# A change to a kernel

A Trainium2 kernel in raw Bass. Each change is traced through the code before it is run; then its result is given, and at the end why.

## The inputs

From the reference program:

~~~python
D_MODEL = 1024
BATCH = 1
SEQ = 256
DEPTH = 2
N_HEADS = 16
HEAD_DIM = D_MODEL // N_HEADS
CONV_WIDTH = 31
D_FF = ((8 * D_MODEL // 3) + 127) // 128 * 128
N_EXPERTS = 8
TOP_K = 2
Q_BLOCK = 128
EPS = 1e-6
N_A_LAYERS = (DEPTH + 1) // 2
N_B_LAYERS = DEPTH - N_A_LAYERS
N_DENSE = (DEPTH + 1) // 2
N_MOE = DEPTH // 2
FORGET_BIAS_MEAN = 2.0
DEPTH_2 = 1
HEAD_DIM_2 = 64
MIX_WIDTH = D_MODEL
ATT_HEADS = 8
GDN_HEADS = 8
ATT_WIDTH = ATT_HEADS * HEAD_DIM_2
GDN_WIDTH = GDN_HEADS * HEAD_DIM_2
MOBA_BLOCK = 256
MOBA_TOPK = 3
MOBA_QCHUNK = 32
GDN_CHUNK = 64
CONV_WIDTH_2 = 4
D_FF_2 = 4 * D_MODEL
REL_BUCKETS = 32
REL_MAX_EXACT = 16
REL_MAX_DIST = 128
IN_SIZES = [ATT_WIDTH, ATT_WIDTH, ATT_WIDTH, 3 * GDN_WIDTH, GDN_WIDTH, GDN_HEADS, GDN_HEADS]
IN_COLS = sum(IN_SIZES)
_drawn_inputs = setup_inputs
def setup_inputs(seed=0):
    out = dict(first_inputs(seed))
    for name, value in second_inputs(seed + 1).items():
        if name != "x":
            out[name + "_2"] = value
    return out
def setup_inputs(seed=0):
    import zlib
    import numpy as np
    out = dict(_drawn_inputs(seed))
    spreads = {}
    factors = {}
    for name, (base, spread) in spreads.items():
        noise = np.random.default_rng([zlib.crc32(name.encode()), seed]).standard_normal(out[name].shape)
        drawn = base * np.exp(spread * noise) if base else spread * noise
        out[name] = __import__('jax').numpy.asarray(drawn.astype(out[name].dtype))
    for name, factor in factors.items():
        out[name] = (out[name] * factor).astype(out[name].dtype)
    return out
~~~

## The kernel

This version passes the check below. Parts that the changes do not touch are left out, as marked.

~~~python
from contextlib import ExitStack
import numpy as np
import concourse.bass as bass
from concourse import mybir
F32 = mybir.dt.float32
I32 = mybir.dt.int32
F32R = mybir.dt.float32r
ALU = mybir.AluOpType
ACT = mybir.ActivationFunctionType
AX = mybir.AxisListType.X
P = 128
D = 1024
SEQ = 256
TT = SEQ // P
# ... lines 15 to 17 left out
HEADS = 16
DH = 64
TAPS = 31
FF = 2816
FT = FF // P
# ... lines 23 to 25 left out
CHUNK = 64
TAPS2 = 4
FF2 = 4096
FT2 = FF2 // P
# ... lines 30 to 36 left out
UNIT = 4096
N_WIN, N_WOUT, N_FFN, N_Q, N_KV, N_O = 4, 2, 17, 2, 4, 2
NATIVE = N_WIN + 1
N_PRE = NATIVE + 1 + N_FFN + N_Q + N_KV + N_O
PER_EXPERT = 17
RAW = 3
SPLIT = 3
HALF = UNIT // 2
IN_HALVES = 2 * N_WIN
HALVES = 33
# ... lines 47 to 52 stand in the diff
CONST = {n: i * P for i, n in enumerate(CONST_NAMES)}
LEVEL0 = len(CONST_NAMES) * P
IDENT64 = LEVEL0 + LEVELS * CHUNK
DECAY64 = IDENT64 + CHUNK
CONST["ident"] = DECAY64 + CHUNK
IOTA8 = CONST["ident"] + P
# ... lines 59 to 63 left out
N_CONST = SELECT + EXPERTS
# ... lines 65 to 112 left out
class Banks:
    def __init__(self, full, free):
        self.full, self.free, self.uses, self.at, self.next = full, free, [0] * 8, {}, 0
    def add(self, name):
        b = self.next
        self.at[name] = (b, self.uses[b])
        self.uses[b] += 1
        self.next = (b + 1) % 8
    def add_at(self, name, b):
        self.at[name] = (b, self.uses[b])
        self.uses[b] += 1
# ... lines 124 to 130 left out
def build(nc, dr, out, dbg=None):
    with ExitStack() as ctx:
        def sb(name, cols, dt=F32):
            return ctx.enter_context(nc.sbuf_tensor(name, [P, cols], dt))
        sems = {}
        def S(name):
            if name not in sems:
                sems[name] = ctx.enter_context(nc.semaphore(name))
            return sems[name]
# ... lines 140 to 151 left out
        big, big_r = sb2("big", 8192)
        f1, f1_r = sb2("f1", 2048)
        f2, f2_r = sb2("f2", 2048)
# ... lines 155 to 161 left out
        ss = sb("ss", 16)
# ... lines 163 to 166 left out
        ps = [ctx.enter_context(nc.psum_tensor(f"ps{b}", [P, 512], F32)) for b in range(8)]
        X = x_t[:, :].rearrange("p (t d) -> p t d", t=TT)
# ... lines 169 to 177 left out
        pre = Banks([S(f"full{b}") for b in range(8)], [S(f"free{b}") for b in range(8)])
# ... lines 179 to 210 left out
            pre.add(("cv", i))
        pre.add_at(("cv", CONV_PE[4]), pre.at[("a", DC - 1)][0])
        pre.add(("hk",))
        pre.add(("mu",))
        pre.add(("var",))
# ... lines 216 to 224 stand in the diff
        plan_norm(pre, 2)
        idle = [b for b in range(4) if b != pre.at[("T", 2, 0)][0]]
        pre.add_at(("R", 2), idle[2])
        for n, b in enumerate((idle[0], idle[1], 7, idle[2])):
            pre.add_at(("q", n), b)
        pre.next = pre.at[("T", 2, 0)][0]
# ... lines 231 to 235 left out
        for tt, c, b in ((0, 0, 6), (0, 1, 5), (1, 0, 4), (1, 1, 7)):
            pre.add_at(("wo", tt, c), b)
        pre.next = (pre.next + 4) % 8
# ... lines 239 to 248 left out
        for tt in range(TT):
# ... lines 250 to 256 left out
        for tt in range(TT):
            post.add(("v2", tt))
        post.add(("gT",))
        for tt, j in ((0, 0), (0, 1), (0, 2), (1, 0)):
# ... lines 261 to 265 left out
        for n, tt in (("QT", 0), ("QDT", 0), ("KK", 0), ("QT", 1), ("QDT", 1),
                      ("KK", 1), ("QK", 0), ("C0", 0), ("QK", 1), ("C0", 1)):
# ... lines 268 to 275 left out
        for tt in range(TT):
# ... lines 277 to 287 left out
        for tt in range(TT):
# ... lines 289 to 293 left out
        for tt in range(TT):
            for c in range(2):
                post.add_at(("mlp", tt, c), 4 + 2 * tt + c)
        def opened(pe, B, name):
            b, k = B.at[name]
            if k:
                pe.wait_ge(B.free[b], k)
            return ps[b]
        def closed(B, name, ins):
            ins.then_inc(B.full[B.at[name][0]], 1)
        def filled(eng, B, name):
            b, k = B.at[name]
            eng.wait_ge(B.full[b], k + 1)
            return ps[b]
        def let_go(B, name, ins):
            b, k = B.at[name]
            ins.then_inc(B.free[b], 1)
            return B.free[b], k + 1
# ... lines 312 to 320 left out
                ins.then_inc(self.sem, 1)
            def join(self, back=0):
                if self.n - back > 0:
                    self.eng.wait_ge(self.sem, self.n - back)
        ATH = big_r[:, 0:1024].rearrange("p (b f s) -> p b f s", b=2, f=2)
# ... lines 326 to 335 stand in the diff
        HT1 = Pair(ht_r[:, :], h_r[:, :], "tcs")
        HTQ = Pair(ht_r[:, :], f1_r[:, :])
        HTW = Pair(f1_r[:, :], f3_r[:, :])
        HTK = Pair(f3_r[:, :], h_r[:, :], "tcs")
        MA = Pair(ht_r[:, 0:1024], ht_r[:, 1024:2048])
        MG = Pair(f3_r[:, 1024:2048], f2_r[:, 0:1024])
        UPAD = SEQ + TAPS - 1
        U = big[:, 0:DC * UPAD].rearrange("p (c s) -> p c s", c=DC)
        CV = big[:, DC * UPAD:DC * UPAD + DC * SEQ].rearrange("p (c s) -> p c s", c=DC)
        SQ = f1[:, :].rearrange("p (c s) -> p c s", c=DC)
        CVB = f3[:, 0:1024].rearrange("p (c s) -> p c s", s=SEQ)
        MUV = f2[:, 0:SEQ]
# ... lines 348 to 363 left out
        KT, KTO = (t[:, :].rearrange("p (c s) -> p c s", s=SEQ) for t in (f1, g1))
        HKBS = [t[:, 1024:2048].rearrange("p (h s) -> p h s", s=SEQ) for t in (f1, f3)]
        HTGH = f1_r[:, 0:1024].rearrange("p (c s) -> p c s", s=P)
        HTGL = f1_r[:, 1024:2048].rearrange("p (c s) -> p c s", s=P)
# ... lines 368 to 375 left out
        ATEH = f2_r[:, 0:1024].rearrange("p (b n) -> p b n", b=2)
# ... lines 377 to 395 left out
        QDT = f1[:, 0:1024].rearrange("p (a s) -> p a s", s=SEQ)
# ... lines 397 to 459 left out
        def _(sp):
            ws = dr["ws"]
            first = slice(CONST["ident"], N_CONST)
# ... lines 463 to 486 left out
            for n in range(N_PRE):
# ... lines 488 to 507 left out
                cols = HALF if n == NATIVE + N_FFN else UNIT
                dst = raw[:, k * UNIT:(k + 1) * UNIT]
                sp.dma_start(dst[:, 0:cols], ws[n, :, 0:cols]).then_inc(S(f"ld_w{k}"), 16)
            def expert_units(i, e):
                for h in range(HALVES):
                    last = h - RING if h >= RING else h + (HALVES - 1 - h) // RING * RING - HALVES
# ... lines 514 to 722 left out
                eng.sem_inc(B.free[B.at[("T", u, j)][0]], 1)
# ... lines 724 to 738 left out
                    dve.sem_inc(B.free[B.at[("T", u, j - 1)][0]], 1)
            if final:
                dve.wait_ge(S("ht_lo"), base + 2 * tiles[-1] + 2)
                dve.sem_inc(B.free[B.at[("T", u, tiles[-1])][0]], 1)
# ... lines 743 to 757 left out
        def pay(ins):
            if owed:
                ins.then_inc(S(owed.pop()), 1)
            return ins
# ... lines 762 to 775 left out
                        ins = nc.tensor.transpose(bank[:, o:o + P], src[:, tt, c * P:(c + 1) * P], C("ident"))
# ... lines 777 to 780 left out
        def half_pe(pe, B, u, half):
            pe.wait_ge(S("x_cols"), cols_before[u] + 2 * half + 2)
            for j in (2 * half, 2 * half + 1):
                bank = opened(pe, B, ("T", u, j))
                for c in range(2 * j, 2 * j + 2):
                    for tt in range(TT):
                        o = (c % 2) * SEQ + tt * P
                        ins = pay(nc.tensor.transpose(bank[:, o:o + P], X[:, tt, c * P:(c + 1) * P], C("ident")))
                closed(B, ("T", u, j), ins)
# ... lines 790 to 792 left out
        def add_columns(dve, B, name, c):
            for tt in range(TT):
                bank = filled(dve, B, (name, tt, c))
                dst = X[:, tt, c * 512:(c + 1) * 512]
                s, k = let_go(B, (name, tt, c), nc.vector.tensor_tensor(dst, dst, bank[:, :], ALU.add))
                dve.wait_ge(s, k)
                dve.sem_inc(S("x_cols"), 1)
        def roots_dve(dve, ch, order):
            for tt in range(TT):
                root(dve, ch, tt, order)
            dve.sem_inc(S("r_ready"), 1)
        def rows_dve(dve, ch, u):
            bank = filled(dve, pre, ("R", u))
            ch(nc.vector.tensor_copy(ROWS[u], bank[:, 0:SEQ]))
            if u == 2:
                ch(nc.vector.tensor_scalar(ROWS_Q, ROWS[u], DH ** -0.5, None, ALU.mult))
            dve.sem_inc(pre.free[pre.at[("R", u)][0]], 1)
# ... lines 810 to 818 left out
        def queries_act(act, B, name, n):
            QZ = QZS[1]
            bank = filled(act, B, (name, n))
            for i in range(2):
                src, head = bank[:, i * SEQ:(i + 1) * SEQ], 4 * n + 2 * i
                nc.scalar.activation(QZ[0:DH, head, :], src[0:DH, :], ACT.Copy, scale=DH ** -0.5).then_inc(S("q_ready"), 1)
# ... lines 825 to 828 left out
        def high_pre(act, quarter_of=None):
            h = todo["high_pre"] if quarter_of == 0 else count("high_pre")
            n, part = pre_unit(h)
            k = (n - N_PRE) % RAW
            if h:
                act.wait_ge(S(f"ld_w{k}"), 16 * sum(1 for m in range(n + 1) if (m - N_PRE) % RAW == k))
            else:
                act.wait_ge(S("ld_second" if quarter_of else "ld_first"), 16)
            if h >= SPLIT:
                act.wait_ge(S("p_used"), h - SPLIT + 1)
            dst, src = half_of(wh, pre_slot(h)), half_of(raw, 2 * k + part)
            if quarter_of is None:
                nc.scalar.activation(dst, src, ACT.Copy).then_inc(S("p_high"), 1)
            else:
                nc.scalar.activation(quarter(dst, quarter_of), quarter(src, quarter_of),
                                     ACT.Copy).then_inc(S("p_high" if quarter_of else "p_quarter"), 1)
        def low_pre(dve, quarter_of=None, quarters=0):
            h = todo["low_pre"] if quarter_of == 0 else count("low_pre")
            n, part = pre_unit(h)
            if quarter_of == 0:
                dve.wait_ge(S("p_quarter"), quarters + 1)
            else:
                dve.wait_ge(S("p_high"), h + 1)
            dst, src, high = half_of(wl, pre_slot(h)), half_of(raw, 2 * ((n - N_PRE) % RAW) + part), half_of(wh, pre_slot(h))
            if quarter_of is not None:
                nc.vector.tensor_tensor(quarter(dst, quarter_of), quarter(src, quarter_of), quarter(high, quarter_of).bitcast(F32),
                                        ALU.subtract).then_inc(S("p_split" if quarter_of else "p_quarter"), 1)
                return
            nc.vector.tensor_tensor(dst, src, high.bitcast(F32), ALU.subtract).then_inc(S("p_split"), 1)
        def high_post(act):
# ... lines 859 to 864 left out
                act.wait_ge(S("last_full"), 2)
            nc.scalar.activation(half_of(wh, h % SPLIT), half_of(raw, 2 * (n % RAW) + part), ACT.Copy).then_inc(S("b_high"), 1)
        def low_post(dve):
            h = count("low_post")
            n, part = h // 2, h % 2
# ... lines 870 to 904 stand in the diff
            for s in range(FT2 // 2):
                bank = filled(act, post, ("up", s))
                ins = nc.scalar.activation(SGF[:, s % 2, :], bank[:, :], ACT.Relu)
                let_go(post, ("up", s), ins)
                if todo["high_post"] < 2 * N_POST:
                    high_post(act)
                act.wait_ge(S("m_square"), s + 1)
                nc.scalar.activation(two(ATH[:, s % 2]), PRF[:, s % 2, :], ACT.Copy).then_inc(S("f_ath"), 1)
                if s and todo["high_post"] < 2 * N_POST:
                    high_post(act)
                if s in (2, 3):
                    nc.scalar.activation(f1[:, 0:D], X[:, s - 2, :], ACT.Square, scale=D ** -0.5,
                                         accum_out=ss[:, s - 2:s - 1]).then_inc(S("sumsq"), 1)
        def mlp_dve(dve):
            for s in range(FT2 // 2):
                b, k = post.at[("up", s)]
                dve.wait_ge(post.free[b], k + 1)
# ... lines 922 to 928 stand in the diff
                    low_post(dve)
        def attention_act(act, B, a, heads, base, beside={}):
            PR, PT = PRS[a], PTS[a]
            def heads_out(n):
                bank = filled(act, B, ("OT", n))
                nc.scalar.activation(HTK.hi[:, 2 * n:2 * n + 2], bank[:, :].rearrange("p (c t s) -> p c t s", t=TT, s=P),
                                     ACT.Copy).then_inc(S("o_high"), 1)
            for h in range(heads + 3):
                if 2 <= h <= heads + 1 and (a or h % 2 == 0):
                    bank = filled(act, B, ("PT", a, h - 2))
                    ins = nc.scalar.activation(PT[:, h % 2, :], bank[:, 0:384], ACT.Copy)
# ... lines 940 to 958 left out
        def high_part(act, i, h):
# ... lines 960 to 963 left out
            nc.scalar.activation(half_of(wh, h % SPLIT), ring_half(h % HALVES), ACT.Copy).then_inc(S("high"), 1)
        def low_part(dve, i, h):
            dve.wait_ge(S("high"), i * HALVES + (h + 1))
            nc.vector.tensor_tensor(half_of(wl, h % SPLIT), ring_half(h % HALVES), half_of(wh, h % SPLIT).bitcast(F32),
                                    ALU.subtract).then_inc(S("split"), 1)
        def item_output(act, i, done, c):
            act.wait_ge(S("e_used"), i * HALVES + SPLIT)
            act.wait_ge(S("e_gs"), i + 1)
            nc.scalar.activation(YS[:, c * 512:(c + 1) * 512], ps[4 + c][:, :], ACT.Copy, scale=GS).then_inc(S(done), 1)
        def gathered(t, half):
            return t[:, 4 * half:4 * half + 4, :].rearrange("p c s -> p (c s)")
        def gather_act(act, misc, half, bank=ps[7]):
            act.wait_ge(S("e_misc"), misc)
            nc.scalar.activation(gathered(HTGH, half), bank[:, :], ACT.Copy).then_inc(S("e_hh"), 1)
        def gather_low(dve, n, half, bank=ps[7]):
# ... lines 979 to 981 left out
        def mix_act(act, name):
            for tt in range(TT):
                for c in range(2):
                    bank = filled(act, post, (name, tt, c))
                    at = tt * D + c * 512
                    nc.scalar.activation(ht_t[:, at:at + 512], bank[:, :], ACT.Square, scale=D ** -0.5,
                                         accum_out=ss[:, 8 + 2 * tt + c:9 + 2 * tt + c]).then_inc(S("post_sq"), 1)
                act.wait_ge(S("post_eps"), (name == "mlp") * TT + tt + 1)
                act.wait_ge(S("post_sq"), 2 * TT * (name == "mlp") + 2 * tt + 2)
                nc.scalar.activation(ss[:, 4 + tt:5 + tt], ss[:, 9 + 2 * tt:10 + 2 * tt], ACT.Sqrt,
                                     bias=ss[:, 8 + 2 * tt:9 + 2 * tt]).then_inc(S("post_root"), 1)
# ... lines 993 to 996 left out
        def delta_act(act, ch):
# ... lines 998 to 1004 left out
            def silu(n):
                act.wait_ge(S("g_conv"), n + 1)
                nc.scalar.activation(GF[:, n, :], GF[:, n, :], ACT.Silu).then_inc(S("g_silu"), 1)
# ... lines 1008 to 1049 left out
        def by_pairs_act(act, n, tt):
            bank = filled(act, post, (n, tt))
            dst = {"KT": KTt[:, tt], "QT": QTt[:, tt], "QDT": QDT[:, :, tt * P:(tt + 1) * P]}[n]
# ... lines 1053 to 1091 left out
        def _(act):
# ... lines 1093 to 1218 left out
                def silu(s):
                    w = 512 if s < 5 else 256
                    act.wait_ge(S("e_gu"), i * 11 + (2 * s + 1))
                    nc.scalar.activation(SG[:, s % 2, 0:w], ps[s % 2][:, 0:w], ACT.Silu).then_inc(S("e_silu"), 1)
# ... lines 1223 to 1286 left out
        def attention_dve(dve, ch, B, a, heads, base, beside=None):
# ... lines 1288 to 1435 left out
        def per_head(a, tt=None):
# ... lines 1437 to 1550 left out
        def scan_dve(dve, ch):
# ... lines 1552 to 1620 left out
            for tt in range(TT):
                dve.wait_ge(S("o_sq"), tt + 1)
                ch(nc.vector.tensor_reduce(TMP[0][:, tt, :], by_dim(OSQ[:, tt, :]), AX, ALU.add))
                dve.sem_inc(S("o_ms"), 1)
# ... lines 1625 to 1631 left out
                dve.sem_inc(S("og_ready"), 1)
# ... lines 1633 to 1642 left out
        def _(dve):
# ... lines 1644 to 1651 left out
            def glu(i):
# ... lines 1653 to 1659 left out
                dve.sem_inc(S("glu"), 1)
# ... lines 1661 to 1693 left out
            dve.sem_inc(pre.free[pre.at[("spread",)][0]], 1)
# ... lines 1695 to 1706 left out
            low_pre(dve)
            low_pre(dve)
# ... lines 1709 to 1711 left out
            add_columns(dve, pre, "wout", 0)
            low_pre(dve)
            lows_dve(dve, pre, 1, "ffn0", HT1, (0, 1))
            add_columns(dve, pre, "wout", 1)
            low_pre(dve)
# ... lines 1717 to 1723 stand in the diff
            lows_dve(dve, pre, 2, "mix1", HTQ, (0, 1), final=False)
            add_columns(dve, pre, "ffd", 1)
            low_pre(dve)
            lows_dve(dve, pre, 2, "mix1", HTQ, (2, 3), final=False)
            roots_dve(dve, ch, 2)
            low_pre(dve)
            rows_dve(dve, ch, 2)
            lows_dve(dve, pre, 2, "kv", HTK, range(4), True)
            dve.wait_ge(S("pad"), 5)
            for n in range(4):
                queries_dve(dve, n)
                low_pre(dve)
# ... lines 1736 to 1755 left out
            dve.wait_ge(S("p_split"), todo["low_pre"])
            dve.sem_inc(S("split"), FREE - 2)
            attention_dve(dve, ch, pre, 0, HEADS, 0, lambda h: low_pre(dve, (h - 8) // 2, 2) if h in (8, 10) else None)
            low_pre(dve)
            dve.wait_ge(S("p_split"), todo["low_pre"])
            dve.sem_inc(S("split"), 2)
            low_part(dve, 0, 0)
            for c in range(2):
                for tt in range(TT):
                    bank = filled(dve, pre, ("wo", tt, c))
                    dst = X[:, tt, c * 512:(c + 1) * 512]
                    s, k = let_go(pre, ("wo", tt, c), nc.vector.tensor_tensor(dst, dst, bank[:, :], ALU.add))
                    dve.wait_ge(s, k)
                    if c:
                        dve.sem_inc(S("x_done"), 1)
# ... lines 1771 to 1782 left out
            with dve.Fori(0, n_items) as i:
                def product(s):
                    w = 512 if s < 5 else 256
                    dve.wait_ge(S("e_gu"), i * 11 + min(2 * s + 2, 11))
                    dve.wait_ge(S("e_silu"), i * 6 + (s + 1))
                    up = ps[2 + s % 2][:, 0:w] if s < 5 else ps[1][:, w:2 * w]
                    nc.vector.tensor_tensor(PRD[:, s % 2, 0:w], up, SG[:, s % 2, 0:w],
                                            ALU.mult).then_inc(S("e_prod"), 1)
# ... lines 1791 to 1829 left out
            dve.sem_inc(S("b_split"), 2)
            dve.wait_ge(S("y_in"), 16 * 2 * TT)
            for r in range(4):
                tt, c = r // 2, r % 2
                dve.wait_ge(S("last_full"), r + 2)
                dst = X[:, tt, c * 512:(c + 1) * 512]
                nc.vector.tensor_tensor(dst, dst, ps[r][:, :], ALU.add).then_inc(S("last_added"), 1)
                if c:
                    dve.wait_ge(S("last_added"), r + 1)
                    dve.sem_inc(S("experts_done"), 1)
# ... lines 1840 to 1858 left out
        def _(pe):
            ident = C("ident")
# ... lines 1861 to 1874 left out
            def half_unit_of(B):
                h = count("half_pre" if B is pre else "half_post")
                if B is pre:
                    pe.wait_ge(S("p_split"), h + 1)
                    return half_of(wh, pre_slot(h)), half_of(wl, pre_slot(h))
                pe.wait_ge(S("b_split"), h + 1)
                return half_of(wh, h % SPLIT), half_of(wl, h % SPLIT)
            def half_used(B):
                used("p_used" if B is pre else "b_used")
            def three(bank, xh, xl, h, l, start, stop, skip=False):
                first = nc.tensor.matmul(bank, xh, h, start=start, stop=False, skip_group_check=skip)
                nc.tensor.matmul(bank, xh, l, start=False, stop=False, skip_group_check=skip)
                return first, nc.tensor.matmul(bank, xl, h, start=False, stop=stop, skip_group_check=skip)
            def lows_ready(u, c, g=0):
                pe.wait_ge(S("ht_lo"), split_base[u] + DC * g + c + 1)
            def features(B, name, pair, ready=None):
                h, l = (t.rearrange("p (c n) -> p c n", c=DC) for t in half_unit_of(B))
                bank = opened(pe, B, name)
                for i in range(2):
                    o = bank[:, i * SEQ:(i + 1) * SEQ].rearrange("p (t s) -> p t s", t=TT)
                    for c in range(DC):
                        if ready and i == 0:
                            ready(c)
                        first, ins = three(o, h[:, c, i * P:(i + 1) * P], l[:, c, i * P:(i + 1) * P], pair.hi[:, c], pair.lo[:, c],
                                           c == 0, c == DC - 1)
                        if i == 0 and c == 0:
                            pay(first)
                closed(B, name, ins)
                half_used(B)
# ... lines 1904 to 1909 left out
            def first_features(u, names, pair):
                units = {}
                def part(n, half):
                    if half == 0:
                        units[n] = tuple(t.rearrange("p (c n) -> p c n", c=DC) for t in half_unit_of(pre))
                        opened(pe, pre, names[n])
                    h, l = units[n]
                    bank = ps[pre.at[names[n]][0]]
                    for i in range(2):
                        o = bank[:, i * SEQ:(i + 1) * SEQ].rearrange("p (t s) -> p t s", t=TT)
                        for c in range(4 * half, 4 * half + 4):
                            if n == 0 and i == 0:
                                lows_ready(u, c)
                            first, ins = three(o, h[:, c, i * P:(i + 1) * P], l[:, c, i * P:(i + 1) * P], pair.hi[:, c], pair.lo[:, c],
                                               i == 0 and c == 0, c == DC - 1, True)
                            if i == 0 and c % 4 == 0:
                                pay(first)
                    if half:
                        closed(pre, names[n], ins)
                        half_used(pre)
                part(0, 0)
                half_pe(pe, pre, u, 1)
                part(1, 0)
                part(0, 1)
                rows_pe(u)
                part(1, 1)
            def tokens(B, names, pair, c0, begin, end, ready=None):
                h, l = (t.rearrange("p (c n) -> p c n", c=4) for t in half_unit_of(B))
                for tt in range(TT):
                    bank = opened(pe, B, names[tt]) if begin else ps[B.at[names[tt]][0]]
                    for k in range(4):
                        if ready and tt == 0:
                            ready(c0 + k)
                        first, ins = three(bank[:, :], pair.hi[:, c0 + k, tt], pair.lo[:, c0 + k, tt], h[:, k, :], l[:, k, :],
                                           begin and k == 0, end and k == 3)
                        if tt == 0 and k == 0:
                            pay(first)
                    if end:
                        closed(B, names[tt], ins)
                half_used(B)
            def down(B, name, s, steps, between=None):
                h, l = (t.rearrange("p (f n) -> p f n", f=2) for t in half_unit_of(B))
                for a in range(TT):
                    for b in range(2):
                        tt, c = (b, a) if between else (a, b)
                        if between and tt and c:
                            between()
                        bank = opened(pe, B, (name, tt, c)) if s == 0 else ps[B.at[(name, tt, c)][0]]
                        cols = slice(c * 512, (c + 1) * 512)
                        for f in range(2):
                            tok = slice(tt * P, (tt + 1) * P)
                            first, ins = three(bank[:, :], ATH[:, s % 2, f, tok], ATL[:, s % 2, f, tok], h[:, f, cols], l[:, f, cols],
                                               s == 0 and f == 0, s == steps - 1 and f == 1)
                            if tt == 0 and c == 0 and f == 0:
                                pay(first)
                        if s == steps - 1:
                            closed(B, (name, tt, c), ins)
                half_used(B)
# ... lines 1968 to 2043 left out
            def in_part(i, h, l, name, o, chunks):
                bank = opened(pe, pre, (name, i)) if chunks[0] == 0 else ps[pre.at[(name, i)][0]]
                into = bank[:, 0:SEQ].rearrange("p (t s) -> p t s", t=TT)
                for c in chunks:
                    if i == 0:
                        lows_ready(0, c)
                    first, ins = three(into, h[:, c, o:o + P], l[:, c, o:o + P], HTC.hi[:, c], HTC.lo[:, c], c == 0, c == DC - 1)
# ... lines 2051 to 2109 left out
            bank = opened(pe, pre, ("hk",))
            ins = nc.tensor.matmul(bank[0:GH, 0:HK], vec[0:BUCKETS, VEC["relb"]:VEC["relb"] + GH], g1[0:BUCKETS, 0:HK], start=True, stop=True)
            closed(pre, ("hk",), ins)
            keep_busy(pre, ("wout", 0, 0), 4)
            tokens(pre, [("wout", tt, 0) for tt in range(TT)], HTW, 0, True, False, lambda k: pe.wait_ge(S("wo_lo"), k + 1))
            tokens(pre, [("wout", tt, 0) for tt in range(TT)], HTW, 4, False, True, lambda k: pe.wait_ge(S("wo_lo"), k + 1))
# ... lines 2116 to 2131 stand in the diff
            for n in range(4):
                features(pre, ("k", n), HTK, (lambda c: lows_ready(2, c, 1)) if n == 0 else None)
            wfh, wfl = (t[:, WF:WF + DC * HEADS].rearrange("p (c n) -> p c n", c=DC) for t in (NH, nl))
            pe.wait_ge(S("nar_low"), 1)
            bank = opened(pe, pre, ("f",))
            for c in range(DC):
                first, ins = three(bank[0:HEADS, 0:SEQ].rearrange("p (t s) -> p t s", t=TT), wfh[:, c, :], wfl[:, c, :],
                                   HTK.hi[:, c], HTK.lo[:, c], c == 0, c == DC - 1)
                if c == 0:
                    pay(first)
# ... lines 2142 to 2154 left out
            first_half = {}
# ... lines 2156 to 2158 left out
            def of_first_heads(c, tt):
# ... lines 2160 to 2163 left out
                for k in range(4):
                    first, _ = three(bank[:, :], HTK.hi[:, k, tt], HTK.lo[:, k, tt], h[:, k, :], l[:, k, :], k == 0, False)
# ... lines 2166 to 2210 left out
            nc.tensor.matmul(bank[:, 0:e8], C("before"), RT[:, 0, :], start=True, stop=True)
            nc.tensor.matmul(bank[:, e8:2 * e8], C("ones"), RT[:, 0, :], start=True, stop=False)
            nc.tensor.matmul(bank[:, e8:2 * e8], C("before"), RT[:, 1, :], start=False, stop=True)
# ... lines 2214 to 2234 left out
            with pe.Fori(0, n_items) as i:
# ... lines 2236 to 2241 left out
                def product(bank, between=None):
                    n, per = 512, HALF // 512
                    for part in range(DC // per):
                        if part and between:
                            between()
                        if part and at["j"] == 1:
                            pe.wait_ge(S("e_miscfree"), i * 2 + 2)
                        h, l = (t.rearrange("p (c n) -> p c n", c=per) for t in half_unit())
                        for c in range(per):
                            k = part * per + c
                            first, ins = three(bank[:, 0:n], HTGH[:, k, :], HTGL[:, k, :], h[:, c, :], l[:, c, :],
                                               k == 0, k == DC - 1)
                            if k == 0:
                                pay(first)
                        if part < DC // per - 1:
                            ins.then_inc(S("e_used"), 1)
                    ins.then_inc(S("e_gu"), 1)
                    owed.append("e_used")
# ... lines 2260 to 2274 left out
                def down_step(s, between=None):
# ... lines 2276 to 2279 left out
                    for part in range(n // 2):
# ... lines 2281 to 2283 left out
                        for f in range(2):
                            t = 2 * part + f
                            for c in range(2):
                                cols = slice(c * 512, (c + 1) * 512)
                                first, ins = three(ps[4 + c][:, :], ATEH[:, s % 2, t * P:(t + 1) * P],
# ... lines 2289 to 2461 left out
            for h in range(GH):
                first, ins = state_product(("B", 0), 0, h), state_product(("B", 1), 1, h)
# ... lines 2464 to 2468 left out
            for h in range(GH):
                first, ins = state_product(("T", 1), 1, h), state_product(("B", 2), 2, h)
# ... lines 2471 to 2474 left out
            for h in range(GH):
                first, ins = state_product(("T", 2), 2, h), query_product(3, h)
# ... lines 2477 to 2480 left out
            for h in range(GH):
                first, ins = query_product(1, h), query_product(2, h)
# ... lines 2483 to 2518 left out
            for a in range(GH // 2):
                first, ins = from_state(1, 1, a), from_state(2, 0, a)
# ... lines 2521 to 2535 left out
            for tt in range(TT):
                pe.wait_ge(S("og_ready"), tt + 1)
                bank = opened(pe, post, ("og", tt))
                for c in range(4):
                    ins = nc.tensor.transpose(bank[:, c * P:(c + 1) * P], OG[:, tt, c * P:(c + 1) * P], ident)
                    if tt == 0 and c == 0:
                        pay(ins)
                closed(post, ("og", tt), ins)
            tokens(post, [("mix", tt, 1) for tt in range(TT)], MA, 0, True, False)
# ... lines 2545 to 2547 left out
            for c in range(2):
                tokens(post, [("mix", tt, c) for tt in range(TT)], MG, 0, False, True)
            keep_busy(post, ("T", 7, 0), 1)
            norm_pe(pe, post, 7, 6)
            keep_busy(post, ("up", 0), 1)
# ... lines 2553 to 2561 stand in the diff
def lay_out(inp):
    ws = np.zeros((POST0 + N_POST, P, UNIT), np.float32)
    n = 0
    def put(*parts):
        nonlocal n
        at = 0
        for a in parts:
            a = a.reshape(P, -1)
            ws[n, :, at:at + a.shape[1]] = a
            at += a.shape[1]
        n += 1
    def columns(w, width=512):
# ... lines 2574 to 2579 left out
    def halves(parts):
        for k in range(0, len(parts), 2):
            put(*parts[k:k + 2])
    def narrow_columns(w):
        w = ktile(w)
        halves([w[:, :, c:c + 256] for c in range(0, w.shape[2], 256)])
    def steps(ups, w_down):
        w, order, per = ktile(w_down), [], 2 * len(ups) // (w_down.shape[0] // P)
        for s in range(len(ups) // per):
            order += ups[per * s:per * (s + 1)]
            if s:
                order.append(w[:, 2 * s - 2:2 * s, :])
        halves(order + [w[:, -2:, :]])
    w_in = inp["conv_w_in"][0]
# ... lines 2594 to 2601 stand in the diff
    w_o = ktile(inp["w_o"][0])
    halves([w_o[:, c:c + 4, n:n + 512] for c in (0, 4) for n in (0, 512)])
    assert n == N_PRE
    for e in range(EXPERTS):
        g, u, d = (ktile(inp[k][0, e]) for k in ("moe_w_gate", "moe_w_up", "moe_w_down"))
        for s in range(6):
            sl = slice(512 * s, min(512 * (s + 1), FF))
# ... lines 2609 to 2611 left out
            else:
                put(np.concatenate([g[:, :, sl], u[:, :, sl]], axis=2))
# ... lines 2614 to 2628 left out
    def cols(name, a):
# ... lines 2630 to 2633 left out
        at = VEC["w_by"] + k * BY * ROUNDS
# ... lines 2635 to 2659 left out
def kernel(**inputs):
# ... lines 2661 to 2664 left out
    dr = {k: nc.dram_tensor("in_" + k, a.shape, F32, kind="ExternalInput").ap() for k, a in arrays.items()}
    dr["scratch"] = nc.dram_tensor("scratch", (GH, HK), F32).ap()
    dr["taps"] = nc.dram_tensor("taps", (len(CONV_PE), P, SEQ + TAPS + 1), F32).ap()
    dr["decays"] = nc.dram_tensor("decays", (HEADS, SEQ), F32).ap()
    dr["sums"] = nc.dram_tensor("sums", (2, TT, GH, CHUNK), F32).ap()
    dr["tokens"] = nc.dram_tensor("tokens", (SEQ, D), F32).ap()
    dr["list"] = nc.dram_tensor("list", (EXPERTS + 4, P, 2), F32).ap()
    dr["items"] = nc.dram_tensor("items", (EXPERTS + 4, P, D), F32).ap()
# ... lines 2673 to 2677 left out
~~~

## The check

Each version is built for the chip and then run in the instruction-level simulator with its race detector on. The run must end, and the outputs must be finite and agree with the reference within bounds. A version can fail by a data race, a semaphore race, a deadlock, NaN or inf, wrong values, a read of memory that it has not written, or a refusal by the build. The simulator fills memory that was never written with NaN and refuses most reads of bytes that still belong to an earlier tile. The race detector takes semaphore waits and drains, with what follows from them, as order. Queue order serves between TensorE's matmuls and transposes, except in the row-tile case below; on another engine it does not order a compute instruction's write after an earlier compute instruction's read, whatever the distance. It also counts as data races, when nothing orders them, two engines on one PSUM bank and 32-partition quadrant, reads included; two matmuls from different row tiles of one tiling mode into one bank and quadrant; and two Pool instructions in which different Q7 cores both read or both write the same 16 partitions, the cores being counted from each operand's start partition. A wait on an engine's compute instruction covers its earlier compute instructions. Most reads of SBUF or PSUM bytes last written under another tensor's name are refused, padding included.

## Change 1, to the kernel above

~~~diff
--- before.py
+++ after.py
@@ -47,6 +47,8 @@
 RING = 9
 FREE = RING
 FFN_HALVES = FT + FT // 2
+STEPS = -(-FF // 512)
+FFN_AT = 2 * (STEPS - 1) + 1
 N_POST = 3 + 3 + 1 + 2 + 16
 POST0 = N_PRE + EXPERTS * PER_EXPERT
 CONST_NAMES = ["anti", "causal", "before", "ones", "iota", "tri64", "all64"]
@@ -216,9 +218,15 @@
         pre.add_at(("spread",), 6)
         plan_four(pre, "wout")
         plan_norm(pre, 1)
-        pre.add_at(("R", 1), 4)
-        for i in range(FT):
-            pre.add_at(("ff", i), (i + pre.at[("T", 1, 3)][0] + 1) % 4)
+        for s in range(STEPS):
+            for tt in range(TT):
+                pre.add_at(("G", s, tt), tt if s else 3 + 2 * tt)
+            if s:
+                for tt in range(TT):
+                    pre.add_at(("ft", s - 1, tt), 2 + tt if s > 1 else 7 - 2 * tt)
+            for tt in range(TT if s < STEPS - 1 else 0):
+                pre.add_at(("U", s, tt), 2 + tt if s else 4 + 2 * tt)
+        pre.add_at(("ft", STEPS - 1, 0), 2)
         for tt in range(TT):
             for c in range(2):
                 pre.add_at(("ffd", tt, c), 4 + 2 * tt + c)
@@ -326,10 +334,10 @@
         ATL = big_r[:, 1024:2048].rearrange("p (b f s) -> p b f s", b=2, f=2)
         PRF = big[:, 2048:3072].rearrange("p (b n) -> p b n", b=2)
         SGF = big[:, 3072:4096].rearrange("p (b n) -> p b n", b=2)
-        ROWS = {1: f2[:, 0:SEQ], 2: big[:, 3072:3072 + SEQ]}
+        ROWS = {2: big[:, 3072:3072 + SEQ]}
         ROWS_Q = big[:, 3072 + SEQ:3072 + 2 * SEQ]
-        GATE = f2[:, 512:1024].rearrange("p (b n) -> p b n", b=2)
-        UPS = f2[:, 1024:1536].rearrange("p (b n) -> p b n", b=2)
+        SGT, PRT = (f2[:, 1024 * k:1024 * (k + 1)].rearrange("p (t n) -> p t n", t=TT) for k in range(2))
+        FTH, FTL = (big_r[:, 2048 * k:2048 * (k + 1)].rearrange("p (b f s) -> p b f s", b=2, f=4) for k in range(2))
         DUMP = f2[:, 1024:2048]
         NH = mid_r[:, 0:DC * (HEADS + 2 * GH)]
         HTC = Pair(ht_r[:, :], gb_r[:, :])
@@ -870,35 +878,82 @@
             dve.wait_ge(S("b_high"), h + 1)
             nc.vector.tensor_tensor(half_of(wl, h % SPLIT), half_of(raw, 2 * (n % RAW) + part),
                                     half_of(wh, h % SPLIT).bitcast(F32), ALU.subtract).then_inc(S("b_split"), 1)
+        def width(s):
+            return 512 if s < STEPS - 1 else 256
+        def tiles_of(buffers, s, tt):
+            if s < STEPS - 1:
+                return buffers[:, s % 2, :, tt * P:(tt + 1) * P]
+            return buffers[:, s % 2, 0:2, :]
         def ffn_act(act):
+            def silu(s):
+                w = width(s)
+                for tt in range(TT):
+                    bank = filled(act, pre, ("G", s, tt))
+                    if s:
+                        b, k = pre.at[("U", s - 1, tt)]
+                        act.wait_ge(pre.free[b], k + 1)
+                    nc.scalar.activation(SGT[:, tt, 0:w], bank[:, 0:w], ACT.Silu, scale=ss[:, 6 + tt:7 + tt]).then_inc(S("f_silu"), 1)
+                    if s < STEPS - 1:
+                        act.wait_ge(S("f_silu"), 2 * s + tt + 1)
+                        act.sem_inc(pre.free[pre.at[("G", s, tt)][0]], 1)
+            def tiles_high(s):
+                for tt in range(TT if s < STEPS - 1 else 1):
+                    bank = filled(act, pre, ("ft", s, tt))
+                    dst = tiles_of(FTH, s, tt)
+                    nc.scalar.activation(dst, bank[:, :].rearrange("p (f n) -> p f n", f=dst.shape[1]), ACT.Copy).then_inc(S("f_ath"), 1)
+            def highs(n):
+                for _ in range(n):
+                    high_pre(act)
             table_for(act, ACT.Silu)
-            for s in range(FT // 2):
-                for i in (2 * s, 2 * s + 1):
-                    act.wait_ge(S("f_gate"), i + 1)
-                    nc.scalar.activation(SGF[:, i % 2, 0:SEQ], GATE[:, i % 2, :], ACT.Silu).then_inc(S("f_silu"), 1)
-                    if i < FT - 1:
-                        high_pre(act)
-                    act.wait_ge(S("f_prod"), i + 1)
-                    nc.scalar.activation(ATH[:, s % 2, i % 2, :], PRF[:, i % 2, 0:SEQ], ACT.Copy).then_inc(S("f_ath"), 1)
-                if 0 < s < FT // 2 - 1:
-                    high_pre(act)
+            highs(2)
+            act.wait_ge(S("r_ready"), 1)
+            silu(0)
+            highs(3)
+            silu(1)
+            highs(1)
+            tiles_high(0)
+            for s in range(1, STEPS - 1):
+                highs(3 if s == 1 else 5)
+                silu(s + 1)
+                highs(1)
+                tiles_high(s)
+            highs(2)
+            tiles_high(STEPS - 1)
         def ffn_dve(dve):
-            for s in range(FT // 2):
-                for i in (2 * s, 2 * s + 1):
-                    bank = filled(dve, pre, ("ff", i))
-                    nc.vector.tensor_tensor(GATE[:, i % 2, :], bank[:, 0:SEQ], ROWS[1], ALU.mult).then_inc(S("f_gate"), 1)
-                    ins = nc.vector.tensor_tensor(UPS[:, i % 2, :], bank[:, SEQ:2 * SEQ], ROWS[1], ALU.mult)
-                    s_up, k_up = let_go(pre, ("ff", i), ins)
-                    if i < FT - 1:
-                        low_pre(dve)
-                    dve.wait_ge(S("f_silu"), i + 1)
-                    dve.wait_ge(s_up, k_up)
-                    nc.vector.tensor_tensor(PRF[:, i % 2, 0:SEQ], UPS[:, i % 2, :], SGF[:, i % 2, 0:SEQ], ALU.mult).then_inc(S("f_prod"), 1)
-                    dve.wait_ge(S("f_ath"), i + 1)
-                    nc.vector.tensor_tensor(ATL[:, s % 2, i % 2, :], PRF[:, i % 2, 0:SEQ], ATH[:, s % 2, i % 2, :].bitcast(F32),
+            def product(s):
+                w = width(s)
+                for tt in range(TT):
+                    if s < STEPS - 1:
+                        name = ("U", s, tt)
+                        up = filled(dve, pre, name)[:, :]
+                    else:
+                        name = ("G", s, tt)
+                        up = filled(dve, pre, name)[:, w:2 * w]
+                        filled(dve, pre, ("ft", s - 1, tt))
+                    dve.wait_ge(S("f_silu"), 2 * s + tt + 1)
+                    let_go(pre, name, nc.vector.scalar_tensor_tensor(PRT[:, tt, 0:w], up, ss[:, 6 + tt:7 + tt], SGT[:, tt, 0:w],
+                                                                     ALU.mult, ALU.mult))
+            def tiles_low(s):
+                for tt in range(TT if s < STEPS - 1 else 1):
+                    bank = filled(dve, pre, ("ft", s, tt))
+                    dst, high = tiles_of(FTL, s, tt), tiles_of(FTH, s, tt)
+                    dve.wait_ge(S("f_ath"), 2 * s + tt + 1)
+                    nc.vector.tensor_tensor(dst, bank[:, :].rearrange("p (f n) -> p f n", f=dst.shape[1]), high.bitcast(F32),
                                             ALU.subtract).then_inc(S("f_at"), 1)
-                if 0 < s < FT // 2 - 1:
+                    dve.wait_ge(S("f_at"), 2 * s + tt + 1)
+                    dve.sem_inc(pre.free[pre.at[("ft", s, tt)][0]], 1)
+            def lows(n):
+                for _ in range(n):
                     low_pre(dve)
+            for s in range(STEPS - 1):
+                lows(2 if s == 1 else 4)
+                product(s)
+                lows(2)
+                if s == STEPS - 2:
+                    product(STEPS - 1)
+                tiles_low(s)
+            lows(2)
+            tiles_low(STEPS - 1)
         def two(a):
             return a.rearrange("p f s -> p (f s)")
         def mlp_act(act):
@@ -922,7 +977,7 @@
                 nc.vector.tensor_tensor(PRF[:, s % 2, :], SGF[:, s % 2, :], SGF[:, s % 2, :], ALU.mult).then_inc(S("m_square"), 1)
                 if todo["low_post"] < 2 * N_POST:
                     low_post(dve)
-                dve.wait_ge(S("f_ath"), FT + s + 1)
+                dve.wait_ge(S("f_ath"), FFN_AT + s + 1)
                 nc.vector.tensor_tensor(two(ATL[:, s % 2]), PRF[:, s % 2, :], two(ATH[:, s % 2]).bitcast(F32),
                                         ALU.subtract).then_inc(S("f_at"), 1)
                 if s and todo["low_post"] < 2 * N_POST:
@@ -1717,7 +1772,6 @@
             lows_dve(dve, pre, 1, "ffn0", HT1, (2, 3))
             roots_dve(dve, ch, 1)
             low_pre(dve)
-            rows_dve(dve, ch, 1)
             ffn_dve(dve)
             low_pre(dve)
             add_columns(dve, pre, "ffd", 0)
@@ -2116,16 +2170,60 @@
             tokens(pre, [("wout", tt, 1) for tt in range(TT)], HTW, 0, True, False)
             half_pe(pe, pre, 1, 0)
             tokens(pre, [("wout", tt, 1) for tt in range(TT)], HTW, 4, False, True)
-            first_features(1, [("ff", 0), ("ff", 1)], HT1)
-            for s in range(FT // 2):
-                for i in (2 * s, 2 * s + 1):
-                    if s:
-                        features(pre, ("ff", i), HT1)
+            def step(name, s):
+                return [(name, s, tt) for tt in range(TT)]
+            def ffn_up(name, s):
+                tokens(pre, step(name, s), HT1, 0, True, False)
+                tokens(pre, step(name, s), HT1, 4, False, True)
+            def ffn_transposes(s):
+                for tt in range(TT):
+                    b, k = pre.at[("U" if s < STEPS - 1 else "G", s, tt)]
+                    pe.wait_ge(pre.free[b], k + 1)
+                    name = ("ft", s, tt if s < STEPS - 1 else 0)
+                    bank = opened(pe, pre, name) if tt == 0 or s < STEPS - 1 else ps[pre.at[name][0]]
+                    for f in range(width(s) // P):
+                        o = f * P if s < STEPS - 1 else f * SEQ + tt * P
+                        ins = nc.tensor.transpose(bank[:, o:o + P], PRT[:, tt, f * P:(f + 1) * P], ident)
+                        if tt == 0 and f == 0:
+                            pay(ins)
+                    if tt or s < STEPS - 1:
+                        closed(pre, name, ins)
+            def ffn_down(s, between=None):
+                last = s == STEPS - 1
+                pe.wait_ge(S("f_at"), FFN_AT if last else 2 * s + 2)
+                for j in range(1 if last else 2):
+                    h, l = (t.rearrange("p (f n) -> p f n", f=2) for t in half_unit_of(pre))
+                    for a in range(TT):
+                        for b in range(2):
+                            tt, c = (b, a) if between else (a, b)
+                            if between and tt and c:
+                                between()
+                            first_half = s == 0 and j == 0
+                            bank = opened(pe, pre, ("ffd", tt, c)) if first_half else ps[pre.at[("ffd", tt, c)][0]]
+                            cols, tok = slice(c * 512, (c + 1) * 512), slice(tt * P, (tt + 1) * P)
+                            for f in range(2):
+                                first, ins = three(bank[:, :], FTH[:, s % 2, 2 * j + f, tok], FTL[:, s % 2, 2 * j + f, tok],
+                                                   h[:, f, cols], l[:, f, cols], first_half and f == 0, last and f == 1)
+                                if a == 0 and b == 0 and f == 0:
+                                    pay(first)
+                            if last:
+                                closed(pre, ("ffd", tt, c), ins)
+                    half_used(pre)
+            tokens(pre, step("G", 0), HT1, 0, True, False, lambda c: lows_ready(1, c))
+            half_pe(pe, pre, 1, 1)
+            tokens(pre, step("U", 0), HT1, 0, True, False)
+            tokens(pre, step("G", 0), HT1, 4, False, True, lambda c: lows_ready(1, c))
+            tokens(pre, step("U", 0), HT1, 4, False, True)
+            for s in range(STEPS - 1):
+                ffn_up("G", s + 1)
+                ffn_transposes(s)
                 if s:
-                    pe.wait_ge(S("f_at"), 2 * s)
-                    down(pre, "ffd", s - 1, FT // 2)
-            pe.wait_ge(S("f_at"), FT)
-            down(pre, "ffd", FT // 2 - 1, FT // 2, lambda: half_pe(pe, pre, 2, 0))
+                    ffn_down(s - 1)
+                if s < STEPS - 2:
+                    ffn_up("U", s + 1)
+            ffn_transposes(STEPS - 1)
+            ffn_down(STEPS - 2)
+            ffn_down(STEPS - 1, lambda: half_pe(pe, pre, 2, 0))
             first_features(2, [("q", 0), ("q", 1)], HTQ)
             for n in (2, 3):
                 features(pre, ("q", n), HTQ)
@@ -2553,9 +2651,9 @@
             for s in range(FT2 // 2):
                 features(post, ("up", s), HT1, (lambda c: lows_ready(7, c)) if s == 0 else None)
                 if s:
-                    pe.wait_ge(S("f_at"), FT + s)
+                    pe.wait_ge(S("f_at"), FFN_AT + s)
                     down(post, "mlp", s - 1, FT2 // 2)
-            pe.wait_ge(S("f_at"), FT + FT2 // 2)
+            pe.wait_ge(S("f_at"), FFN_AT + FT2 // 2)
             down(post, "mlp", FT2 // 2 - 1, FT2 // 2)
 def ktile(w):
     return w.reshape(-1, P, w.shape[1]).transpose(1, 0, 2)
@@ -2594,8 +2692,17 @@
     pairs(w_in[:, :D], w_in[:, D:])
     columns(inp["conv_w_out"][0])
     wg, wu = ktile(inp["ffn_w_gate"][0]), ktile(inp["ffn_w_up"][0])
-    steps([np.concatenate([wg[:, :, i * P:(i + 1) * P], wu[:, :, i * P:(i + 1) * P]], axis=2) for i in range(FT)],
-          inp["ffn_w_down"][0])
+    wd = ktile(inp["ffn_w_down"][0])
+    cut = [slice(512 * s, 512 * (s + 1)) for s in range(STEPS - 1)] + [slice(512 * (STEPS - 1), FF)]
+    def by_block(w):
+        return [w[:, 0:4, :], w[:, 4:8, :]]
+    g_of = [by_block(wg[:, :, c]) for c in cut[:-1]] + [by_block(np.concatenate([wg[:, :, cut[-1]], wu[:, :, cut[-1]]], axis=2))]
+    u_of = [by_block(wu[:, :, c]) for c in cut[:-1]]
+    d_of = [[wd[:, 4 * s:4 * s + 2, :], wd[:, 4 * s + 2:4 * s + 4, :]] for s in range(STEPS - 1)] + [[wd[:, 4 * (STEPS - 1):FT, :]]]
+    order = [g_of[0][0], u_of[0][0], g_of[0][1], u_of[0][1]]
+    for s in range(STEPS - 1):
+        order += g_of[s + 1] + (d_of[s - 1] if s else []) + (u_of[s + 1] if s < STEPS - 2 else [])
+    halves(order + d_of[-2] + d_of[-1])
     narrow_columns(inp["w_q"][0])
     narrow_columns(inp["w_kvf"][:, :D])
     columns(inp["w_kvf"][:, D:2 * D])
~~~

### Trace

1. The diff, hunk by hunk.
 - Constants: STEPS = 6 and FFN_AT = 11.
 - Bank plan: G, U and ft replace ff and R1. ffd stays on banks 4 to 7.
 - Views: SGT and PRT cover f2[0:2048]. FTH is big[0:2048] and FTL is big[2048:4096]. ROWS[1], GATE and UPS go.
 - ffn_act and ffn_dve are rewritten (f_silu, f_ath, f_at, pre.free, p_high, p_split).
 - mlp_dve counts from FFN_AT.
 - rows_dve for norm 1 goes.
 - PE: token-major up products, transposes of PRT, down products.
 - The PE mlp waits use FFN_AT.
 - lay_out reorders the FFN halves.

2. Bank order. G(0) is on 3, 5 and U(0) on 4, 6. G(1..5) are on 0, 1. ft(0) is on 7, 5. U(1..4) and ft(1..4) are on 2, 3, and ft(5) is on 2. Does `uses` follow the PE order? The plan for s >= 1 adds G(s), ft(s-1), U(s). The PE loop at s-1 issues `ffn_up("G", s)`, `ffn_transposes(s-1)`, then `ffn_up("U", s)`. Bank 5 runs G(0,1), ft(0,1), ffd(0,1) and bank 2 runs U1, ft1, U2, ft2 and so on. Both agree.

3. The T(1) banks. Their plan is left out. Sequential banks of the kind `add` gives, starting at 3, would put wout on 3-6 and T(1) on 7, 0, 1, 2; that fits the old `(i + T13 + 1) % 4`. Then G(0) opens wout's banks 3 and 5. U(0,1) opens wout's bank 6, after half_pe(1,1). Nothing in that order waits on itself, though the placement is inferred.

4. Weight order. PE consumes g0a, u0a, g0b, u0b; then G1, U1; then G2, d0, U2; G3, d1, U3; G4, d2, U4; G5, d3; d4; d5. `order` builds 4+4+6+6+6+4 = 30, and d4 and d5 add three, giving 33 = FFN_HALVES. A G half is 4*512 columns and a down half 2*1024, both 2048. Step 5 joins 256 gate and 256 up columns; `up` reads [w:2w]. The shapes hold.

5. Split counts. The old ACT calls were 21 + 9 = 30. The new ones are 2+3+1, then 3+1, then three times 6, then 2 = 30. DVE: 4+2, 2+2, three times 6, 2 = 30. The indexing after the FFN is unchanged.

6. Can the three slots deadlock? high(h) needs p_used for h-3, paid by the next group's first PE instruction. Number the halves F0..F32 and suppose F0-F2 are split before ffn_dve.
 - ACT does F3, F4, silu(0), F5-F7, silu(1), F8, tiles 0. F8 needs F5's release, paid by ft(0)'s first transpose, which waits for product(0). DVE runs product(0) after lows F3-F6, all available. silu(1) needs G1 (F4, F5) and product(0); both arrive.
 - Next: F9-F11, silu(2), F12, tiles 1. F11 needs F8, paid at F9; DVE splits F9, F10 after tiles_low(0), which follows tiles_high(0). F12 needs F9, paid by ft(1) after product(1), which DVE does after F10.
 - s = 2: F14 needs F11, paid by U2's first matmul, which opens bank 2 once ft(1) is freed. ACT has already done tiles 1. F13-F17 pass, and F18 waits on ft(2) after product(2).
 - End: F25-F29, silu(5), F30 (needs F27, paid by ft(4)), tiles 4, F31, F32. F32 needs F29, paid by ft(5), which needs product(5) and bank 2. DVE runs F29, F30, product(5), tiles_low(4) before F31, so it proceeds.
 With only two halves split before, each list shifts by one: silu(1) still has F5, product(4) has F25, and d3b (F29) precedes product(5). No cycle there either.

7. SGT and PRT reuse. silu(s) overwrites SGT[:, tt] after `act.wait_ge(pre.free[b], k + 1)` of U(s-1, tt), which product's let_go gives. product(s), s = 1..4, overwrites PRT after U(s, tt) is full; PE issued those matmuls after ft(s-1), and TensorE matmuls complete in program order. The last product has G5, issued before ft(4); could it overwrite PRT early? `filled(dve, pre, ("ft", s - 1, tt))` closes that.

8. First writes to f2. ACT writes SGT after r_ready, and DVE writes PRT after f_silu, which follows ACT's earlier writes to DUMP. Norm 2's later dump follows ffd, later on PE than ft(5).

9. FTH and FTL. ft(s) is issued after down(s-2), so `filled(..., ("ft", s, tt))` protects parity s % 2 for both writers. down(s) waits f_at 2s+2, and the last waits 11. f_at follows the DVE read of FTH, hence f_ath. ATH = [2,4,256] gives four tiles by 128 tokens for s < 5 and [2,256] for s = 5; the transpose offset `f * SEQ + tt * P` agrees. ROWS[2] overlaps FTL parity 1 at 3072, but its writer waits for the R2 bank, later on PE than ffn_down(5).

10. PSUM sharing. ACT and DVE both read ft banks: DVE waits f_ath 2s+tt+1 first. Both read G5: DVE waits f_silu 11, 12. The Trainium skill's PSUM page counts two reading engines on one bank and quadrant as a collision, and these waits keep them apart. The banks of G(0) to G(4) are freed after ACT waits f_silu, ft banks after DVE waits f_at.

11. Semaphore owners. free[0] gets increments from ACT (G1-G4) and DVE (T(1,1), G5). Each use opens only after PE waits for the previous count, so two increments are never outstanding together. f_ath and f_at end at 5*2+1 = 11, which the mlp waits use. f_silu ends at 12.

12. Accumulation. `first_half and f == 0` starts each ffd bank once. Step 5 closes it with f == 1. Only ffd matmuls touch banks 4-7 between. With `between`, (0,0), (1,0), (0,1) close before half_pe(2,0); add_columns c = 0 needs just the first two.

13. Operands. scalar_tensor_tensor has one PSUM tensor, one SBUF tensor and a [P,1] scalar, so the one-PSUM-input rule of the Trainium skill's PSUM page holds. PE reads PRT from SBUF.

14. Norm factor. silu and product read ss[:, 6+tt] after `act.wait_ge(S("r_ready"), 1)`. Who writes columns 6, 7, and whether norm 0 also raises r_ready, is in lines left out. ROWS had keys 1 and 2 only, consistent with roots_dve(…, 1) being first. Arithmetic: silu(r*g) * (r*u), as before.

15. Weighing. No fault follows from printed lines. The riskiest new access is product(5) overwriting PRT, closed by the extra ft(4) wait; the residual risk is the hidden root column, its count and the T(1) placement. The forecast is a pass.

Verdict before the run: it passes the check (chance of passing: 80 in 100).

### Result

The version passed the check.

## Why change 1 passed

A near version deadlocked:

~~~text
DeadlockException: Deadlock detected!
simulate(): machine quiescent with 17 timeline(s) still parked — deadlock:
  Core 0: ACT waits for PE, PE waits for ACT.
  The program has branches, so an instruction said to be still to come may never run.
  Core 0: ACT is stuck at I-1525 (Activation, kernel.py:849): p_used (Sem185) is 21 and must be >= 22. PE I-5654 (Matmult, kernel.py:2186) would add 1, but PE is stuck at it; 39 more instructions would add to it.
  Core 0: PE is stuck at I-5654 (Matmult, kernel.py:2186): free2 (Sem110) is 6 and must be >= 7. ACT I-1748 (Activation, 
~~~

From that version to this one:

~~~diff
--- before.py
+++ after.py
@@ -222,9 +222,9 @@
             for tt in range(TT):
                 pre.add_at(("G", s, tt), tt if s else 3 + 2 * tt)
-            for tt in range(TT if s < STEPS - 1 else 0):
-                pre.add_at(("U", s, tt), 2 + tt if s else 4 + 2 * tt)
             if s:
                 for tt in range(TT):
                     pre.add_at(("ft", s - 1, tt), 2 + tt if s > 1 else 7 - 2 * tt)
+            for tt in range(TT if s < STEPS - 1 else 0):
+                pre.add_at(("U", s, tt), 2 + tt if s else 4 + 2 * tt)
         pre.add_at(("ft", STEPS - 1, 0), 2)
         for tt in range(TT):
~~~

The rule comes from the code: `add_at` gives each bank use its number in plan order, and `opened` makes PE wait for that many releases. The plan for a bank must therefore follow PE's issue order.

PE issues `ffn_up("G", s + 1)`, then `ffn_transposes(s)`, then `ffn_up("U", s + 1)`. From s = 2 on, `ft` and `U` share banks 2 and 3. The passing plan adds `("ft", s - 1, tt)` before `("U", s, tt)`, so ft(1) waits only for U(1)'s release and U(2) waits for ft(1)'s.

The near version numbered U(2) first. Its ft(1) then needed a release from U(2), which PE issues only later. The message fits: PE holds at a Matmult that would add to p_used, with free2 at 6 and 7 wanted. That is likely ft(1)'s first transpose, which carries the owed increment through `pay(ins)`.

ACT's p_used wait (21, 22 wanted) also fits. With 8 conv-input halves and 4 wout halves before the FFN, F9's release is number 22, and `high_pre` for F12 needs it. ACT's wait is a consequence; the misnumbered bank use is the cause.

The other reuse hazard, PRT under the last product, is closed by `filled(dve, pre, ("ft", s - 1, tt))`.

On a chip. No chip run of this version is shown, and a pass in the simulator leaves that open.

The trace in hindsight. The forecast was right. Step 2 decided it: it compared the plan's G(s), ft(s-1), U(s) with PE's order and named bank 2's run U1, ft1, U2, ft2, exactly what the near version broke. Step 6 correctly made F12 depend on ft(1)'s first transpose, where the near run stopped.

Step 9 has one false name: the [2,4,256] view is `FTH`, while `ATH` is [2,2,256]; its conclusion about the shapes stands. The recounts hold: 30 splits before and after, 33 halves, f_ath and f_at at 11, f_silu at 12.

Steps 3, 8 and 14 leaned on left-out lines: the T(1) banks, the earlier DUMP writes, and the root columns with r_ready. Step 6 assumed the number of halves split beforehand. The pass settles these doubts for the simulated run.

To carry over. When a change interleaves two kinds of product on the same PSUM banks and use numbers are assigned by a separate plan, write out each shared bank's sequence in the plan and in PE's issue order past the first trip, and require them to be identical.
